# A change to a kernel

A Trainium2 kernel in raw Bass. Each change is traced through the code before it is run; then its result is given, and at the end why.

## The inputs

From the reference program:

~~~python
D_MODEL = 1024
BATCH = 1
SEQ = 256
DEPTH = 2
N_EVEN = (DEPTH + 1) // 2
N_ODD = DEPTH // 2
MLA_HEADS = 8
MLA_Q_RANK = 384
MLA_KV_RANK = 256
MLA_NOPE = 64
MLA_ROPE = 32
MLA_V = 64
MLA_QK = MLA_NOPE + MLA_ROPE
Q_BLOCK = 128
RET_HEADS = 8
RET_DK = 64
RET_DV = 64
RET_CHUNK = 128
RET_DECAY_BASE = 5.0
GLA_HEADS = 4
GLA_DK = 128
GLA_DV = 256
GLA_GATE_RANK = 16
GLA_TAU = 16.0
GLA_CHUNK = 64
D_FF = 2816
CONV_W = 3
ROPE_THETA = 10000.0
EPS = 1e-6
EVEN_SPLIT = (MLA_Q_RANK, MLA_KV_RANK, MLA_ROPE,
              RET_HEADS * RET_DK, RET_HEADS * RET_DK, RET_HEADS * RET_DV, RET_HEADS * RET_DV)
EVEN_IN = MLA_Q_RANK + MLA_KV_RANK + MLA_ROPE + 2 * RET_HEADS * RET_DK + 2 * RET_HEADS * RET_DV
EVEN_OUT = MLA_HEADS * MLA_V + RET_HEADS * RET_DV
ODD_SPLIT = (GLA_HEADS * GLA_DK, GLA_HEADS * GLA_DK, GLA_HEADS * GLA_DV, GLA_HEADS * GLA_DV,
             GLA_GATE_RANK, GLA_GATE_RANK)
ODD_OUT = GLA_HEADS * GLA_DV
GRID_W = 64
CTX_LEN = 256
ATT_HEADS = 8
def setup_inputs(seed=0):
    out = dict(first_inputs(seed))
    for name, value in second_inputs(seed + 1).items():
        if name != "x":
            out[name + "_2"] = value
    return out
def setup_inputs(seed=0):
    import zlib
    import numpy as np
    out = dict(_drawn_inputs(seed))
    spreads = {}
    factors = {'mla_q_norm': 8.0,
     'mla_kv_norm': 8.0,
     'mla_q_head_norm': 8.0,
     'mla_k_head_norm': 8.0,
     'ret_out_norm': 4.107,
     'gla_b_gate_fwd': 3.365,
     'gla_b_gate_bwd': 3.527,
     'gla_out_norm': 3.943,
     'ffn_conv_b': 3.226,
     'norm1_g_2': 7.67,
     'norm2_g_2': 5.42,
     'conv_b_2': 64.0,
     'attn_sink_2': 8.0,
     'g_att_2': 8.0,
     'g_ml_2': 8.0,
     'b_router_2': 6.631,
     'final_g_2': 7.998}
    for name, (base, spread) in spreads.items():
        noise = np.random.default_rng([zlib.crc32(name.encode()), seed]).standard_normal(out[name].shape)
        drawn = base * np.exp(spread * noise) if base else spread * noise
        out[name] = jnp.asarray(drawn.astype(out[name].dtype))
    for name, factor in factors.items():
        out[name] = (out[name] * factor).astype(out[name].dtype)
    return out
~~~

## The kernel

This version passes the check below. Parts that the changes do not touch are left out, as marked.

~~~python
from collections import namedtuple
from contextlib import ExitStack
import numpy as np
import concourse.bass as bass
from concourse import mybir
from concourse.alu_op_type import AluOpType as ALU
ACT = mybir.ActivationFunctionType
AX = mybir.AxisListType
F32 = mybir.dt.float32
I32 = mybir.dt.int32
F32R = mybir.dt.float32r
BF16 = mybir.dt.bfloat16
P = 128
T = 256
TT = T // P
D = 1024
KD = D // P
# ... lines 18 to 21 left out
MH, MQK, MNOPE, MROPE, MV = 8, 96, 64, 32, 64
# ... lines 23 to 29 left out
CAP = 15.0
# ... lines 31 to 36 left out
COLS = {}
NCOLS = 0
for _name, _n in (("mix_even", 8), ("mix_odd", 8), ("ffn", 16), ("conv_w", 132), ("conv_b", 44), ("q_norm", 3),
                  ("kv_norm", 2), ("ret_g", 4), ("gla_g", 8), ("norm1", 16), ("norm2", 16), ("b_mod", 96),
                  ("conv_w2", 40), ("conv_b2", 8), ("g_att", 8), ("g_ml", 8), ("final", 8), ("cond", 16),
                  ("b_gates", 8), ("qh", 1), ("kh", 1)):
    COLS[_name] = NCOLS
    NCOLS += _n
ROWS = {}
NROWS = 0
for _name, _n in (("qh", 96), ("kh", 96), ("theta", 16), ("sink", 16), ("b_router", 8)):
    ROWS[_name] = NROWS
    NROWS += _n
CST = {}
# ... lines 51 to 56 left out
NKEEP = CST["relp"]
# ... lines 58 to 68 left out
def expert_pieces(x):
    up = [[Piece(w, (0, x), r * 512, (r + 1) * 512, j * NM, (j + 1) * NM) for w in ("exp_w1_2", "exp_w3_2")]
          for j in range(NP) for r in range(2)]
    return up + [Piece("exp_w2_2", (0, x), c * 256, (c + 1) * 256, 0, D) for c in range(KF // 2)]
# ... lines 73 to 79 stand in the diff
assert sum(FILL.values()) == MOD_PIECES
ONE = [(0, q) for q in range(4)]
NORM = {"even": ONE, "ffn0": ONE, "odd": ONE, "ffn1": ONE, "n1_0": [(1, q) for q in range(4)] + ONE,
        "n2_0": [(hf, q) for q in range(4) for hf in range(2)], "n1_1": ONE + [(1, q) for q in range(4)],
        "n2_1": ONE, "final": ONE}
ROUTED = 80
MIXED = {"even": 0, "odd": 2, "mix0": 4, "mix1": 8}
def constants():
# ... lines 88 to 107 left out
    ang = np.stack([(tok // 64).astype(np.float32)[:, None] * inv16, (tok % 64).astype(np.float32)[:, None] * inv16], 1)
    axial = np.stack([np.cos(ang), np.sin(ang)], 1)
# ... lines 110 to 127 left out
class Lane:
    def __init__(self, engine, sig, name):
        self.engine, self.sig, self.order, self.steps, self.told = engine, sig, sig(name), 0, {}
    def step(self, ins):
        ins.then_inc(self.order, 1)
        self.steps += 1
        self.engine.wait_ge(self.order, self.steps)
    def tell(self, ins, name):
        ins.then_inc(self.sig(name), 1)
        self.told[name] = self.told.get(name, 0) + 1
        self.engine.wait_ge(self.sig(name), self.told[name])
    def wait(self, name, n):
        self.engine.wait_ge(self.sig(name), n)
def build(nc, A, out):
    ctx = ExitStack()
    with ctx:
        def sb(name, shape, dt=F32):
            return ctx.enter_context(nc.sbuf_tensor(name, shape, dt))
        sems = {}
        def sig(name):
            if name not in sems:
                sems[name] = ctx.enter_context(nc.semaphore(name))
            return sems[name]
        def sb_twice(name, shape):
            at = -(-nc.sbuf_base // 32) * 32
            return sb(name, shape), nc.alloc_sbuf_tensor_at(name + "_r", shape, F32R, offset=at)
        ring, ring_lo = sb_twice("ring", [P, SLOTS, SLOT])
        ring_hi = sb("ring_hi", [P, HIS, SLOT], F32R)
        res = sb("res", [P, 2, KD, T])
# ... lines 157 to 160 left out
        temp = sb("temp", [P, 1024])
        cst = sb("cst", [P, NKEEP])
        cols = sb("cols", [P, NCOLS])
        rows = sb("rows", [P, NROWS])
        mods = sb("mods", [P, 2, 48, 2])
        stat = sb("stat", [P, 96])
        passes = sb("passes", [P, 2], I32)
        ps = ctx.enter_context(nc.psum_tensor("ps", [P, 8, 512], F32))
        def keep(name, n):
            return cst[:, CST[name]:CST[name] + n]
        def col(name, i):
            return cols[:, COLS[name] + i:COLS[name] + i + 1]
        ident, ones = keep("ident", P), keep("ones", P)
        rstds = areaA[:, 10368:10880]
        warm = sb("warm", [P, 1])
# ... lines 176 to 195 left out
        kr = area(temp, 512, TT, MROPE)
        qsq, ksq = area(areaB, 0, TT * MH, MQK), area(areaB, 2048, TT * MH, MNOPE)
        rT = area(spare, 0, 8, T)
        decay = area(extra_f, 0, RH, TT, T)
        sdec = area(areaB, 0, 2, 2, TT * T)
        roT, rsq = area(areaB, 2048, 2, T), area(areaB, 2560, 2, TT * 2, RD)
        ang = area(temp, 0, TT, 48)
# ... lines 203 to 209 stand in the diff
        la = area(areaA, 8256, 2, TT, 512)
        gaT = area(areaA, 10880, T)
        kdT = area(areaB, 0, 2, TT, 512)
        glam = area(areaB, 2048, 6, P)
# ... lines 214 to 249 left out
        before, slots = moe_const[:, 0:P], moe_const[:, P:2 * P]
        xexp = [area(extra, 2048 * i, 2, KD, P) for i in range(2)]
        msil = area(temp, 0, 2, NM)
        mprod = area(temp, 512, 2, NM)
        mturn = area(areaA, 10240, 2, NM)
        combine, taken, rank = (stat[:, 16 * i:16 * i + 16].rearrange("p (t e) -> p t e", t=TT) for i in range(3))
        modrow = area(res[:, 1, :, :].rearrange("p k t -> p (k t)"), 0, 2, 256)
        cond32 = area(res[:, 1, :, :].rearrange("p k t -> p (k t)"), 512, KD, 32)
# ... lines 258 to 268 left out
        first_split = {}
# ... lines 270 to 273 left out
        RET_AT = [5, 7, 9, 11]
# ... lines 275 to 285 left out
        def _(pe):
# ... lines 287 to 501 left out
            def attend_mla():
# ... lines 503 to 528 left out
                def turn_ret(t, g):
                    pe.wait_ge(sig("ret_rope"), g + 1)
                    u = take("ret_T", t, g, bank=2)
                    for j in range(4):
# ... lines 533 to 538 stand in the diff
                    if n + 2 < len(MLA):
                        scores(n + 2)
                    fill(1)
                    turn_p(n)
                    if n:
                        pv(n - 1)
                    if n in RET_AT:
                        turn_ret(*divmod(RET_AT.index(n), 2))
                pv(len(MLA) - 1)
            def attend_pairs(l):
# ... lines 549 to 593 left out
                for n in range(len(hv)):
                    turn_p(n)
                    if n + 2 < len(hv):
                        scores(n + 2)
                    if n >= 2 and n % 2 == 0:
                        pv(n // 2 - 1)
                    if n >= 2 and n % 2 == 1:
# ... lines 601 to 607 stand in the diff
                for m2 in range(2):
                    m = mm(ps[:, u.bank, 2 * m2:2 * m2 + 2], modrow[:, i % 2, m2 * P:(m2 + 1) * P], keep("modsel", 2))
                full(m, u)
            filled = [0]
            def fill(n):
                for i in range(filled[0], filled[0] + n):
                    l, c = divmod(i, MOD_PIECES // 2)
                    v = chunk(Piece("w_mod_2", l, 0, D, c * 256, (c + 1) * 256), SLOT, "p (k c) -> p k c", k=8)
                    u = take("mod", i, bank=7)
                    for half in range(2):
                        for strip in range(4):
                            k = 2 * strip + half
                            m = mm(ps[32 * strip:32 * strip + 32, u.bank, 0:256], cond32[:, k, :], v[:, k, :],
                                   half == 0, half == 1)
                    full(m, u)
                    release_with(u)
# ... lines 624 to 631 stand in the diff
            w = ("w_in_even", 0)
            tokens("even_in", w, 0, 0, 512)
            tokens("even_in", w, 1, 512, EVEN["rq"])
            tokens("even_in", w, 2, EVEN["rq"], EVEN["rk"])
            parts(2, 2, "even")
# ... lines 637 to 644 left out
            tokens("even_in", w, 3, EVEN["rk"], EVEN["rv"])
# ... lines 646 to 654 left out
            tokens("even_in", w, 4, EVEN["rv"], EVEN["rg"])
# ... lines 656 to 664 left out
            tokens("even_in", w, 5, EVEN["rg"], EVEN["end"])
# ... lines 666 to 674 left out
            def ret_scores(p):
                us = [take("ret_s", p, hd, bank=2 * (p % 2) + hd) for hd in range(2)]
                if p == 0:
                    keep_warm(us[0], 4)
                    pe.wait_ge(sig("ret_T"), 4)
                    parts(5, 5, "even")
# ... lines 681 to 1077 left out
                scatter(NE - 1).then_inc(sig("scattered"), 1)
            pe.wait_ge(sig("scattered"), n_passes * 1)
            for u in moe_acc:
                pe.sem_inc(bank_full[u.bank], 1)
# ... lines 1082 to 1091 stand in the diff
                    sp.wait_ge(*chunks[n - SLOTS][2])
                end = at + P * size_of(src)
                sp.dma_start(view, A["stream"][at:end].rearrange("(p n) -> p n", p=P)).then_inc(slot_full[n % SLOTS], 16)
                at = end
            GROUP = NE // 2 * CPE
            def load_expert(group, n):
                e, c = divmod(n, CPE)
                slot = moe["plan"][n][0]
                sp.dma_start(ring[:, slot, :], A["experts"][group * (NE // 2) + e, c, :, :]).then_inc(slot_full[slot], 16)
            def opened(i, n):
                sem, value, per = moe["plan"][n - SLOTS][2]
                sp.wait_ge(sem, i * (per // 2) + value)
                sp.sem_inc(sig("slot_open"), 1)
            for n in range(SLOTS):
                sp.wait_ge(*chunks[moe["chunk"] + n - SLOTS][2])
                load_expert(0, n)
            sp.wait_ge(sig("passes"), 1)
            last = sp.value_load(passes[0:1, 1:2], min_val=1, max_val=3)
            with sp.Fori(0, last) as i:
# ... lines 1111 to 1116 left out
            for i in range(4):
                sp.wait_ge(sig("out_ready"), i + 1)
                sp.dma_start(out[:, 2 * i:2 * i + 2, :], h[:, 0, 2 * i:2 * i + 2, :]).then_inc(sig("out_stored"), 16)
            sp.wait_ge(sig("out_stored"), 64)
# ... lines 1121 to 1127 stand in the diff
                    hf, k = divmod(i, KD)
                    pool.wait_ge(sig("h_hi"), rested[0] + i + 1)
                    pool.tensor_tensor(h_lo[:, hf, k, :], h[:, hf, k, :], h_hi[:, hf, k, :].bitcast(F32),
                                       ALU.subtract).then_inc(sig("h_lo"), 1)
                rested[0] += n * KD
            h_rest(1)
            pool.dma_start(areaA[:, 10560:11072], C[:, CST["relp"]:CST["relp"] + 512]).then_inc(sig("even_loaded"), 16)
            pool.dma_start(areaB[:, 7424:7936], C[:, CST["relm"]:CST["relm"] + 512]).then_inc(sig("even_loaded"), 16)
# ... lines 1136 to 1139 left out
            for d, x in enumerate(("fwd", "bwd")):
                pool.dma_start(wg[GR * d:GR * d + GR, d, :], A[f"gla_w_gate_{x}"][0]).then_inc(sig("gla_const"), 16)
                pool.dma_start(wg[2 * GR:2 * GR + 1, d, :], A[f"gla_b_gate_{x}"]).then_inc(sig("gla_const"), 16)
            def split_hidden(n, src, hi, lo):
# ... lines 1144 to 1146 left out
                pool.tensor_tensor(lo, src, hi.bitcast(F32), ALU.subtract).then_inc(sig("hidden_ready"), 1)
# ... lines 1148 to 1154 left out
            pool.dma_start(res[:, 1, :, :], A["ctxT"]).then_inc(sig("ctx_loaded"), 16)
# ... lines 1156 to 1171 left out
            with pool.Fori(0, n_passes) as i:
                for e in range(NE):
                    for j in range(NP):
# ... lines 1175 to 1180 left out
                        pool.tensor_tensor(lo, mturn[:, n % 2, :], hi.bitcast(F32),
                                           ALU.subtract).then_inc(sig("moe_hidden"), 1)
# ... lines 1183 to 1191 left out
        def evacuate(lane, copy, ahead, first, last, tag, c0, c1, tiles, mine, dst, name):
            for j, a in enumerate(range(c0, c1, 512)):
                b = min(a + 512, c1)
                ahead(min(first + 2 * j + 4, last))
                for t in tiles:
                    if t % 2 == mine:
                        u = look(lane.engine, tag, j, t)
                        ins = copy(dst(t, a - c0, b - c0), ps[:, u.bank, 0:b - a])
# ... lines 1200 to 1215 left out
        def _(act):
            L = Lane(act, sig, "act_step")
            def copy(dst, src):
                return act.activation(dst, src, ACT.Copy)
            added = [0]
            def squares(tag, a=0, b=None):
                steps = NORM[tag]
                for i in range(a, len(steps) if b is None else b):
                    hf, q = steps[i]
                    if tag == "even":
                        L.wait("x_loaded", 16)
                    elif tag == "n1_0" and hf == 1:
                        L.wait("ctx_loaded", 16)
                    else:
                        added[0] += 1
                        L.wait("res_part", added[0])
                    if i >= 2:
                        L.wait("square_used", squares.before + i - 1)
                    L.tell(act.activation(temp[:, 512 * (i % 2):512 * (i % 2) + 512],
                                          res[:, hf, 2 * q:2 * q + 2, :].rearrange("p a b -> p (a b)"), ACT.Square),
                           "square")
                    if i == len(steps) - 1:
                        squares.before += len(steps) - 1
            squares.before = 0
            def preload(function):
                L.step(act.activation(warm[:, :], ones[:, 0:1], function))
            def root(tag, a=0):
                squares(tag, a)
                u, n = look(act, "norm", tag), T * len({hf for hf, _ in NORM[tag]})
                free(L, act.activation(rstds[:, 0:n], ps[:, u.bank, 0:n], ACT.Sqrt, bias=eps, scale=1.0 / D), u,
                     "root_ready")
            def rstd(v, n):
                L.step(act.activation(v, v, ACT.Sqrt, bias=eps, scale=1.0 / n))
            def attend_mla():
                for n, (t, hd) in enumerate(MLA):
# ... lines 1251 to 1254 left out
                    free(L, act.activation(mla_p[:, n % 3, :], ps[:, u.bank, 0:T], ACT.Exp, bias=stat[:, n:n + 1],
                                           scale=MQK ** -0.5, accum_out=stat[:, 16 + n:17 + n]), u, "att_p")
                    fill(1)
                    if n % 2:
# ... lines 1259 to 1266 stand in the diff
            def attend_pairs(l):
                hv = halves(l)
                def copy_pT(n):
# ... lines 1270 to 1272 left out
                    free(L, copy(pair_pT[:, j % 2, 1, 0:hv[n].keys, (n % 2) * P:(n % 2 + 1) * P],
                                 ps[:, u.bank, 0:hv[n].keys * P].rearrange("p (k c) -> p k c", c=P)), u, "pair_pT_act")
                for n, w in enumerate(hv):
                    L.wait("pair_m", 16 * l + n + 1)
                    for hd in range(2):
# ... lines 1278 to 1280 left out
                        free(L, act.activation(pair_p[:, 2 * (n % 2) + hd, 0:w.keys * P], ps[:, u.bank, 0:w.keys * P],
                                               ACT.Exp, bias=pair_neg[:, i:i + 1], scale=AD ** -0.5,
# ... lines 1283 to 1290 left out
                    if n in (2, 3):
                        hi_upto(first_split[f"out{l}"] + n - 1)
                copy_pT(len(hv) - 1)
            def weights_hi(j):
# ... lines 1295 to 1299 left out
                L.tell(copy(ring_hi[:, j % HIS, 0:size], ring[:, n % SLOTS, 0:size]), "weights_hi")
            his, rounded = [0], [0]
            def hi_upto(n):
                while his[0] < n:
                    weights_hi(his[0])
                    his[0] += 1
            def h_rounded(n):
                for i in range(n * KD):
                    hf, k = divmod(i, KD)
                    L.wait("h_raw", rounded[0] + i + 1)
                    L.tell(copy(h_hi[:, hf, k, :], h[:, hf, k, :]), "h_hi")
                rounded[0] += n * KD
            def pairs_hi(tag, fps, gain):
                for fp in fps:
                    u = look(act, tag, "mixT", fp)
                    if gain(2 * fp) is None:
                        L.tell(copy(h_hi[:, 0, 2 * fp:2 * fp + 2, :],
                                    ps[:, u.bank, :].rearrange("p (a b) -> p a b", a=2)), "mixT_hi")
                        continue
                    for f in (2 * fp, 2 * fp + 1):
                        L.tell(act.activation(h_hi[:, 0, f, :], ps[:, u.bank, (f % 2) * T:(f % 2 + 1) * T], ACT.Copy,
                                              scale=gain(f)), "mixT_hi")
            def mixT_hi(tag, tiles, gain):
                for t in tiles:
                    for g in range(2):
                        u = look(act, tag, "mixT", t, g)
                        for j in range(4):
                            f = 4 * g + j
                            dst, src = h_hi[:, t // 2, f, (t % 2) * P:(t % 2 + 1) * P], ps[:, u.bank, j * P:(j + 1) * P]
                            scale = 1.0 if gain(f) is None else gain(f)
                            L.tell(act.activation(dst, src, ACT.Copy, scale=scale), "mixT_hi")
            filled = [0]
            def turned_mod(i):
                l, c = divmod(i, MOD_PIECES // 2)
                u = look(act, "modT", i)
                free(L, copy(mods[:, l, 2 * c:2 * c + 2, :], ps[:, u.bank, 0:4].rearrange("p (a b) -> p a b", a=2)), u)
            def fill(n):
                for i in range(filled[0], filled[0] + n):
                    u = look(act, "mod", i)
                    free(L, copy(modrow[:, i % 2, :], ps[:, u.bank, 0:256]), u, "mod_row")
# ... lines 1340 to 1361 stand in the diff
            hi_upto(j + 4)
            part_copy("even_in", pe_, 0, 0, 512)
            hi_upto(j + 6)
            part_copy("even_in", pe_, 1, 512, EVEN["rq"])
            L.wait("part_dve", PARTS["even_dve"] + 2)
            for t in range(TT):
                for i, (a, n) in enumerate(((0, CQ), (CQ, CKV), (EVEN["kr"], MROPE))):
                    L.step(act.activation(qsq[:, 0:4, :].rearrange("p a b -> p (a b)")[:, 0:n], pe_[:, t, a:a + n], ACT.Square,
# ... lines 1370 to 1373 left out
            hi_upto(j + 8)
            part_copy("even_in", pe_, 2, EVEN["rq"], EVEN["rk"])
            for g in range(3):
                u = look(act, "mla_cT", g)
                for f in range(2 * g, min(2 * g + 2, 5)):
                    gain = col("q_norm", f) if f < 3 else col("kv_norm", f - 3)
                    ins = act.activation(cT[:, f, :], ps[:, u.bank, (f % 2) * T:(f % 2 + 1) * T], ACT.Copy, scale=gain)
                    if f == min(2 * g + 1, 4):
                        free(L, ins, u, "mla_cT")
                    else:
                        L.step(ins)
            hi_upto(j + 10)
            part_copy("even_in", pe_, 3, EVEN["rk"], EVEN["rv"])
            L.wait("latent_scale", 1)
            for half in range(2):
                for t in range(TT):
                    u = look(act, "mla_q", t, half)
                    dst = qh[:, t, 4 * half:4 * half + 4, :].rearrange("p a b -> p (a b)")
                    free(L, act.activation(dst, ps[:, u.bank, 0:384], ACT.Copy, scale=stat[:, t:t + 1]), u)
            L.tell(act.activation(qsq, qh.rearrange("p t h d -> p (t h) d"), ACT.Square), "heads_sq")
            hi_upto(j + 11)
# ... lines 1395 to 1397 left out
            hi_upto(j + 12)
            part_copy("even_in", pe_, 4, EVEN["rv"], EVEN["rg"])
            for half in range(2):
                for t in range(TT):
                    u = look(act, "mla_kv", t, half)
                    dst = kv[:, t, 4 * half:4 * half + 4, :].rearrange("p a b -> p (a b)")
                    free(L, act.activation(dst, ps[:, u.bank, :], ACT.Copy, scale=stat[:, 2 + t:3 + t]), u)
# ... lines 1405 to 1408 left out
            preload(ACT.Silu)
            for t in range(TT):
                u = look(act, "even_in", 5, t)
                free(L, act.activation(pe_[:, t, EVEN["rg"]:EVEN["end"]], ps[:, u.bank, :], ACT.Silu), u, "part_act")
            act.sem_inc(sig("proj_act"), 1)
            preload(ACT.Exp)
            for t in range(TT):
                for g in range(2):
                    u = look(act, "mla", "qT", t, g)
                    free(L, act.activation(qT[0:MQK, 4 * g:4 * g + 4, t * P:(t + 1) * P],
                                           ps[0:MQK, u.bank, :].rearrange("p (a b) -> p a b", a=4), ACT.Copy,
                                           scale=col("qh", 0)[0:MQK, :]), u, "mla_qT")
            attend_mla()
            preload(ACT.Sqrt)
            def ret_oT(p):
                u = look(act, "ret_o", p)
                free(L, copy(roT[:, p % 2, :], ps[:, u.bank, 0:T]), u, "ret_oT")
# ... lines 1426 to 1562 left out
            for l in range(2):
# ... lines 1564 to 1571 left out
                for g in range(4):
                    ins = act.activation(gates[0:4, g, :], ps[32 * g:32 * g + 4, u.bank, :], ACT.Tanh,
                                         bias=cols[0:4, COLS["b_gates"] + 4 * l + g:COLS["b_gates"] + 4 * l + g + 1],
                                         scale=1.0 / CAP)
# ... lines 1576 to 1682 left out
            def expert_hi(i, n):
# ... lines 1684 to 1687 left out
                copy(ring_hi[:, (moe["split"] + n) % HIS, :], ring[:, s, :]).then_inc(sig("weights_hi"), 1)
            def expert_out(e):
                act.activation(yexp[0], ps[:, 2:4, :].rearrange("p a b -> p (a b)"), ACT.Copy,
                               scale=wcur[:, e % 2:e % 2 + 1]).then_inc(sig("yexp_hi"), 1)
# ... lines 1692 to 1727 left out
        def _(dve):
            L = Lane(dve, sig, "dve_step")
            S, TTN, TS, STT = L.step, dve.tensor_tensor, dve.tensor_scalar, dve.scalar_tensor_tensor
            def copy(dst, src):
                return dve.tensor_copy(dst, src)
# ... lines 1733 to 1735 left out
            def norm(n, gain, shift=None, name="h_ready", split=False):
                norms[0] += 1
                rs = rstds[:, 0:n * T]
                L.wait("root_ready", norms[0])
                S(dve.reciprocal(rs, rs))
                for i in range(n * KD):
                    hf, k = divmod(i, KD)
                    if shift:
                        if k % 4 == 0:
                            S(TTN(h[:, hf, k:k + 4, :], res[:, hf, k:k + 4, :],
                                  bc(rs[:, hf * T:(hf + 1) * T], 1, [P, 4, T]), ALU.mult))
                        ins = TS(h[:, hf, k, :], h[:, hf, k, :], gain(hf, k), shift(hf, k), ALU.mult, ALU.add)
                    else:
                        ins = STT(out=h[:, hf, k, :], in0=res[:, hf, k, :], scalar=gain(hf, k),
                                  in1=rs[:, hf * T:(hf + 1) * T], op0=ALU.mult, op1=ALU.mult)
                    if split:
                        L.tell(ins, "h_raw")
                    else:
                        S(ins)
                    if name == "out_ready" and k % 2:
                        dve.sem_inc(sig(name), 1)
                if name != "out_ready":
                    dve.sem_inc(sig(name), 1)
# ... lines 1759 to 1767 left out
            def lo_upto(n):
                while los[0] < n:
                    weights_lo(los[0])
                    los[0] += 1
# ... lines 1772 to 1809 left out
            def attend_pairs(l):
# ... lines 1811 to 1824 left out
                def copy_pT(n):
# ... lines 1826 to 1828 left out
                    free(L, copy(pair_pT[:, j % 2, 0, 0:hv[n].keys, (n % 2) * P:(n % 2 + 1) * P],
                                 ps[:, u.bank, 0:hv[n].keys * P].rearrange("p (k c) -> p k c", c=P)), u, "pair_pT_dve")
                def heads(j):
                    u = look(dve, "pair", l, "o", j)
                    free(L, copy(pair_oT[:, j % 2, :], ps[:, u.bank, 0:T]), u, "pair_oT")
                    sl = slice(4 * j, 4 * j + 4)
                    L.wait("pair_esink", 8 * l + j + 1)
                    S(TTN(pair_den[:, sl], pair_den[:, sl], pair_sink[:, sl], ALU.add))
# ... lines 1837 to 1848 left out
                for n in range(len(hv)):
# ... lines 1850 to 1856 left out
                    if n in (3, 5):
                        lo_upto(first_split[f"out{l}"] + n // 2)
                heads(len(hv) // 2 - 1)
                output(len(hv) // 2 - 1)
            def pairs_lo(tag, fps, gain):
                for fp in fps:
                    u = look(dve, tag, "mixT", fp)
                    if gain(2 * fp) is None:
                        turned[0] += 1
                        L.wait("mixT_hi", turned[0])
                        free(L, TTN(h_lo[:, 0, 2 * fp:2 * fp + 2, :], ps[:, u.bank, :].rearrange("p (a b) -> p a b", a=2),
                                    h_hi[:, 0, 2 * fp:2 * fp + 2, :].bitcast(F32), ALU.subtract), u, "mixT_ready")
# ... lines 1869 to 1871 left out
                    for f in (2 * fp, 2 * fp + 1):
                        ins = STT(out=h_lo[:, 0, f, :], in0=ps[:, u.bank, (f % 2) * T:(f % 2 + 1) * T], scalar=gain(f),
                                  in1=h_hi[:, 0, f, :].bitcast(F32), op0=ALU.mult, op1=ALU.subtract)
# ... lines 1875 to 1878 left out
            def mixT(tag, tiles, gain):
                for t in tiles:
                    for g in range(2):
                        u = look(dve, tag, "mixT", t, g)
                        for j in range(4):
# ... lines 1884 to 1889 left out
                            if gain(f) is None:
                                ins = TTN(h_lo[at], src, hi, ALU.subtract)
                            else:
                                ins = STT(out=h_lo[at], in0=src, scalar=gain(f), in1=hi, op0=ALU.mult,
                                          op1=ALU.subtract)
                            if j < 3:
                                S(ins)
# ... lines 1897 to 1921 stand in the diff
            TWO_PI = 2 * np.pi
            c1 = 6.28125
            c2 = 0.0019350051879882812
            c3 = float(TWO_PI - c1 - c2)
            magic = 1.5 * 2.0 ** 23
            S(TS(angn, ang, float(1 / TWO_PI), None, ALU.mult))
            S(TS(angn, angn, magic, None, ALU.add))
            S(TS(angn, angn, -magic, None, ALU.add))
# ... lines 1930 to 1945 stand in the diff
            def ret_rope(a):
                x = pe_[:, :, a:a + 512].rearrange("p t (h d) -> p t h d", d=RD)
                x1, x2 = x[:, :, :, 0:32], x[:, :, :, 32:64]
                c, s = (bc(w[:, :, 16:48], 2, [P, TT, RH, 32]) for w in (cos, sin))
# ... lines 1950 to 1952 left out
            lo_upto(j + 4)
            part_copy("even_in", pe_, 0, 0, 512)
            lo_upto(j + 6)
            part_copy("even_in", pe_, 1, 512, EVEN["rq"])
# ... lines 1957 to 1959 left out
            small = [area(temp, 576 + 32 * i, TT, 16) for i in range(2)]
            rope(x[:, :, 0:16], x[:, :, 16:32], kr[:, :, 0:16], kr[:, :, 16:32], turns[:, 4], turns[:, 5], small[0], small[1],
                 turns[:, 6], turns[:, 7])
            lo_upto(j + 8)
            part_copy("even_in", pe_, 2, EVEN["rq"], EVEN["rk"])
            L.wait("part_act", PARTS["even_act"] + 3)
            ret_rope(EVEN["rq"])
            lo_upto(j + 10)
            part_copy("even_in", pe_, 3, EVEN["rk"], EVEN["rv"])
# ... lines 1969 to 1971 left out
            S(dve.tensor_reduce(stat[:, 16:32], qsq, AX.X, ALU.add))
            dve.sem_inc(sig("heads_sumsq"), 1)
            lo_upto(j + 11)
# ... lines 1975 to 1979 left out
            t1, t2 = (area(temp, 256 * i, TT, MH, 16) for i in range(2))
            rope(x1, x2, x1, x2, w[0], w[1], t1, t2, w[2], w[3])
            dve.sem_inc(sig("mla_heads"), 1)
            lo_upto(j + 12)
            part_copy("even_in", pe_, 4, EVEN["rv"], EVEN["rg"])
            L.wait("heads_sq", 2)
            S(dve.tensor_reduce(stat[:, 32:48], ksq, AX.X, ALU.add))
            v = stat[:, 32:48].rearrange("p (t h) -> p t h", t=TT)
            S(TTN(v, v, bc(stat[:, 4:6], 2, [P, TT, MH]), ALU.add))
# ... lines 1989 to 1995 left out
            for t in range(TT):
                for g in range(2):
                    u = look(dve, "mla", "kT", t, g)
# ... lines 1999 to 2005 stand in the diff
                if n < 4:
                    for hd in range(2):
                        u = look(dve, "ret_s", n, hd)
# ... lines 2009 to 2011 left out
                        free(L, STT(out=sdec[:, n % 2, hd, :], in0=ps[:, u.bank, :], scalar=RD ** -0.5,
                                    in1=decay[:, 2 * n + hd, :, :].rearrange("p a b -> p (a b)"), op0=ALU.mult,
                                    op1=ALU.mult), u, "ret_sdec")
                if n == 3:
                    pairs_lo("even", (0, 1), lambda f: None)
                if 1 <= n <= 4:
# ... lines 2018 to 2020 left out
                    S(dve.tensor_reduce(stat[:, 4 * p:4 * p + 4], rsq[:, p % 2, :, :], AX.X, ALU.add))
                    dve.sem_inc(sig("heads_sumsq"), 1)
                    if n == 4:
                        lo_upto(first_split["even_out"] + 1)
# ... lines 2025 to 2033 left out
            pairs_lo("even", (2, 3), lambda f: col("ret_g", f - 4))
            def add_out(tag, after):
                for m in range(KD):
                    lo_upto(first_split[tag] + min(m // 2 + 3, 4))
                    if m == KD - 2:
                        lo_upto(first_split[after] + 1)
                    u = look(dve, tag, m)
                    free(L, TTN(res[:, 0, m, :], ps[:, u.bank, 0:T], res[:, 0, m, :], ALU.add), u,
                         "res_part" if m % 2 else None)
                dve.sem_inc(sig("residual"), 1)
            add_out("even_out", "ffn0")
            def modulations():
                L.wait("mod_done", 1)
                bm = cols[:, COLS["b_mod"]:COLS["b_mod"] + 96]
                m = mods[:, :, :, :].rearrange("p l c x -> p (l c) x")
                S(TTN(m, m, bc(bm, 2, [P, 96, 2]), ALU.add))
                for l in range(2):
                    for j, name in ((1, "norm1"), (4, "norm2")):
                        g = cols[:, COLS[name] + 8 * l:COLS[name] + 8 * l + 8]
                        m = mods[:, l, 8 * j:8 * j + 8, :]
                        S(STT(out=m, in0=m, scalar=1.0, in1=bc(g, 2, [P, 8, 2]), op0=ALU.add, op1=ALU.mult))
            def ffn1(l):
                j = first_split[f"ffn{l}"]
                norm(1, lambda hf, k: col("ffn", 8 * l + k), split=True)
                lo_upto(j + 2)
# ... lines 2059 to 2065 left out
                for m in range(KF):
                    u = look(dve, f"ffn{l}", "up", m)
                    x, y = ps[:, u.bank, 0:T], fconv[:, m % 2, 0:T]
                    w = [col("conv_w", (3 * l + i) * KF + m) for i in range(3)]
                    S(TS(y, x, w[1], col("conv_b", KF * l + m), ALU.mult, ALU.add))
                    S(STT(out=y[:, 1:T], in0=x[:, 0:T - 1], scalar=w[0], in1=y[:, 1:T], op0=ALU.mult, op1=ALU.add))
                    L.tell(STT(out=y[:, 0:T - 1], in0=x[:, 1:T], scalar=w[2], in1=y[:, 0:T - 1],
                               op0=ALU.mult, op1=ALU.add), "conv1")
# ... lines 2074 to 2408 left out
            def gathered_share(dst, bank):
                copy(wcur[:, dst:dst + 1], ps[:, bank, T:T + 1]).then_inc(sig("wcur"), 1)
                copy(put_back[:, dst, :], ps[:, bank, 0:T]).then_inc(sig("wcur"), 1)
# ... lines 2412 to 2414 left out
            def expert_lo(i, n):
                s, j = moe["plan"][n][0], moe["split"] + n
                dve.wait_ge(sig("weights_hi"), i * (NE * CPE) + (j + 1))
                TTN(ring_lo[:, s, :], ring[:, s, :], ring_hi[:, j % HIS, :].bitcast(F32),
                    ALU.subtract).then_inc(sig("weights_lo"), 1)
            def expert_out(e):
                STT(out=yexp[1], in0=ps[:, 2:4, :].rearrange("p a b -> p (a b)"), scalar=wcur[:, e % 2:e % 2 + 1],
                    in1=yexp[0].bitcast(F32), op0=ALU.mult, op1=ALU.subtract).then_inc(sig("yexp"), 1)
            n_passes = dve.value_load(passes[0:1, 0:1], min_val=1, max_val=2)
            with dve.Fori(0, n_passes) as i:
# ... lines 2425 to 2431 left out
                for e in range(NE):
# ... lines 2433 to 2436 left out
                    if e == NE - 1:
                        r_ = rank.rearrange("p t e -> p (t e)")
                        TS(r_, r_, -float(P), None, ALU.add).then_inc(sig("rank"), 1)
# ... lines 2440 to 2476 left out
STREAMED = ["w_in_even", "mla_w_uq", "mla_w_ukv", "w_out_even", "w_in_odd", "w_out_odd", "ffn_w_up", "ffn_w_down",
            "w_mod_2", "w_in_2", "w_out_2", "ffn_w1_2", "ffn_w3_2", "ffn_w2_2", "w_router_2"]
SMALL = ["gla_w_gate_fwd", "gla_b_gate_fwd", "gla_w_gate_bwd", "gla_b_gate_bwd"]
def kernel(**inputs):
# ... lines 2481 to 2484 left out
    I = {k: _np.asarray(v) for k, v in inputs.items()}
# ... lines 2486 to 2490 left out
    bg = _np.zeros((P, 8), _np.float32)
# ... lines 2492 to 2499 left out
    rows = [I["mla_q_head_norm"], I["mla_k_head_norm"], I["ret_theta_fwd"], I["ret_theta_bwd"], I["attn_sink_2"],
# ... lines 2501 to 2511 left out
    A, feed = {}, {}
    for name, a in arrays.items():
        feed[f"in_{name}"] = a
        A[name] = nc.dram_tensor(f"in_{name}", a.shape, _mybir.dt.from_np(a.dtype), kind="ExternalInput").ap()
    out = nc.dram_tensor("out_xT", (P, KD, T), F32, kind="ExternalOutput").ap()
    A["stream"] = nc.dram_tensor("in_stream", (sum(I[w].size for w in STREAMED) + 2 * D * (P - 16),), F32, kind="ExternalInput").ap()
# ... lines 2518 to 2521 left out
~~~

## The check

Each version is built for the chip and then run in the instruction-level simulator with its race detector on. The run must end, and the outputs must be finite and agree with the reference within bounds. A version can fail by a data race, a semaphore race, a deadlock, NaN or inf, wrong values, a read of memory that it has not written, or a refusal by the build. The simulator fills memory that was never written with NaN and refuses most reads of bytes that still belong to an earlier tile. The race detector takes semaphore waits and drains, with what follows from them, as order. Queue order serves between TensorE's matmuls and transposes, except in the row-tile case below; on another engine it does not order a compute instruction's write after an earlier compute instruction's read, whatever the distance. It also counts as data races, when nothing orders them, two engines on one PSUM bank and 32-partition quadrant, reads included; two matmuls from different row tiles of one tiling mode into one bank and quadrant; and two Pool instructions in which different Q7 cores both read or both write the same 16 partitions, the cores being counted from each operand's start partition. A wait on an engine's compute instruction covers its earlier compute instructions. Most reads of SBUF or PSUM bytes last written under another tensor's name are refused, padding included.

## Change 1, to the kernel above

~~~diff
--- before.py
+++ after.py
@@ -73,7 +73,7 @@
 PROJ = {"even_in": 1, "odd_in": 2, "q0": 3, "kv0": 4, "mv0": 5, "o0": 6, "q1": 7, "kv1": 8, "mv1": 9, "o1": 10}
 HALVES = [16, 8]
 MOD_PIECES = 48
-FILL = {"start": 3, "attention": 16, "ret": 2, "even_mix": 2, "ffn0": 6, "odd": 1, "gla_gates": 2, "gla": 8,
+FILL = {"attention": 16, "ret": 4, "even_mix": 3, "ffn0": 6, "odd": 1, "gla_gates": 2, "gla": 8,
         "odd_mix": 3, "ffn1": 5}
 FFN_FILL = [range(4, 22, 4), range(4, 18, 4)]
 PARTS = {"even_act": 0, "even_dve": 0, "odd_act": 7, "odd_dve": 5}
@@ -203,7 +203,7 @@
         angn = area(temp, 96, TT, 48)
         sin = area(areaA, 11088, TT, 48)
         cos = area(areaA, 11184, TT, 48)
-        posi = temp[:, 192:194].bitcast(I32)
+        posi = sb("positions", [P, 2], I32)
         posf = temp[:, 194:196]
         po = area(areaA, 0, TT, ODD["end"])
         gqk = area(areaA, 6208, 8, T)
@@ -533,6 +533,7 @@
                         a = EVEN["rq"] + 512 * g + P * j
                         m = pe.transpose(ps[:, u.bank, j * P:(j + 1) * P], pe_[:, t, a:a + P], ident)
                     full(m, u)
+                pe.wait_ge(sig("setup_act"), 2)
                 scores(0)
                 scores(1)
                 for n in range(len(MLA)):
@@ -601,7 +602,7 @@
                         back(n // 2 - 1)
                 pv(len(hv) // 2 - 1)
                 back(len(hv) // 2 - 1)
-            pe.wait_ge(sig("const_loaded"), 48)
+            pe.wait_ge(sig("cst_loaded"), 16)
             def turn_mod(i):
                 pe.wait_ge(sig("mod_row"), i + 1)
                 u = take("modT", i, bank=6)
@@ -624,8 +625,6 @@
                     if i:
                         turn_mod(i - 1)
                 filled[0] += n
-            pe.wait_ge(sig("setup_act"), 1)
-            fill(FILL["start"])
             sum_squares("even")
             first_split["even_in"] = len(splits)
             h_split(1)
@@ -1082,10 +1081,10 @@
             sum_squares("final")
         @block.sync
         def _(sp):
-            sp.dma_start(cst[:, :], A["consts"][:, 0:NKEEP]).then_inc(sig("const_loaded"), 16)
+            sp.dma_start(cst[:, :], A["consts"][:, 0:NKEEP]).then_inc(sig("cst_loaded"), 16)
+            sp.dma_start(res[:, 0, :, :], A["xT"]).then_inc(sig("x_loaded"), 16)
             sp.dma_start(cols[:, :], A["cols"]).then_inc(sig("const_loaded"), 16)
             sp.dma_start(rows[:, :], A["rows"].partition_broadcast(P)).then_inc(sig("const_loaded"), 16)
-            sp.dma_start(res[:, 0, :, :], A["xT"]).then_inc(sig("x_loaded"), 16)
             at = 0
             for n, (src, view, _, _) in enumerate(chunks):
                 if n >= SLOTS:
@@ -1121,7 +1120,7 @@
         @block.gpsimd
         def _(pool):
             C = A["consts"]
-            pool.dma_start(posi, A["pos"]).then_inc(sig("even_loaded"), 16)
+            pool.dma_start(posi[:, :], A["pos"]).then_inc(sig("pos_loaded"), 16)
             rested = [0]
             def h_rest(n):
                 for i in range(n * KD):
@@ -1259,8 +1258,8 @@
                         x = n // 2
                         L.wait("ret_e", x + 1)
                         L.tell(act.activation(decay[:, x, :, :], decay[:, x, :, :], ACT.Exp), "ret_d")
-                    if n in RET_AT:
-                        t, g = divmod(RET_AT.index(n), 2)
+                    if n - 1 in RET_AT:
+                        t, g = divmod(RET_AT.index(n - 1), 2)
                         u = look(act, "ret_T", t, g)
                         free(L, copy(rT[:, 4 * g:4 * g + 4, t * P:(t + 1) * P],
                                      ps[:, u.bank, :].rearrange("p (a b) -> p a b", a=4)), u, "ret_T")
@@ -1340,22 +1339,25 @@
                     if i:
                         turned_mod(i - 1)
                 filled[0] += n
-            act.wait_ge(sig("const_loaded"), 48)
+            act.wait_ge(sig("cst_loaded"), 16)
+            preload(ACT.Sqrt)
+            squares("even")
+            j = first_split["even_in"]
+            hi_upto(j + 1)
+            root("even", 4)
+            hi_upto(j + 2)
+            h_rounded(1)
+            hi_upto(j + 4)
+            L.wait("setup_dve", 2)
+            L.step(act.activation(sin, ang, ACT.Sin))
+            L.tell(act.activation(cos, ang, ACT.Sin, scale=0.5), "setup_act")
+            act.wait_ge(sig("const_loaded"), 32)
             c = cols[:, COLS["cond"]:COLS["cond"] + 16].rearrange("p (k x) -> p k x", x=2)
-            L.wait("setup_dve", 1)
             L.tell(act.activation(cond32[:, :, 0:2], c, ACT.Silu), "setup_act")
             u16 = stat[:, 80:96]
             L.step(act.activation(u16, rows[:, ROWS["theta"]:ROWS["theta"] + 16], ACT.Exp, scale=-float(np.log(2.0))))
             L.tell(act.activation(temp[:, 256:272], u16, ACT.Ln, scale=-1.0, bias=1.0), "setup_act")
-            L.wait("setup_dve", 2)
-            L.step(act.activation(sin, ang, ACT.Sin))
-            L.tell(act.activation(cos, ang, ACT.Sin, scale=0.5), "setup_act")
-            fill(FILL["start"])
-            j = first_split["even_in"]
-            hi_upto(j + 2)
             preload(ACT.Sqrt)
-            root("even")
-            h_rounded(1)
             def part_copy(tag, dst, i, a, b):
                 u = look(act, tag, i, 0)
                 free(L, copy(dst[:, 0, a:b], ps[:, u.bank, 0:b - a]), u, "part_act")
@@ -1897,25 +1899,12 @@
                             else:
                                 free(L, ins, u, "mixT_ready")
             L.tell(dve.memset(cond32, 0.0), "setup_dve")
-            L.wait("const_loaded", 48)
-            neg_sink = rows[:, ROWS["sink"]:ROWS["sink"] + 16]
-            S(TS(neg_sink, neg_sink, -1.0, None, ALU.mult))
-            bg = cols[:, COLS["b_gates"]:COLS["b_gates"] + 8]
-            S(TS(bg, bg, 1.0 / CAP, None, ALU.mult))
-            L.wait("setup_act", 2)
-            u16, ln16 = stat[:, 80:96], temp[:, 256:272]
-            ser, small = temp[:, 272:288], temp[:, 288:304]
-            S(TS(ser, u16, 1.0 / 7, 1.0 / 6, ALU.mult, ALU.add))
-            for n in (5, 4, 3, 2, 1):
-                S(TTN(ser, ser, u16, ALU.mult))
-                S(TS(ser, ser, 1.0 / n, None, ALU.add))
-            S(STT(out=ser, in0=ser, scalar=-1.0, in1=u16, op0=ALU.mult, op1=ALU.mult))
-            S(TS(small, u16, 1.0 / 16, None, ALU.is_lt))
-            S(TTN(ser, ser, ln16, ALU.subtract))
-            S(TTN(ser, ser, small, ALU.mult))
-            S(TTN(u16, ser, ln16, ALU.add))
-            L.wait("even_loaded", 16)
-            S(copy(posf, posi))
+            L.wait("const_loaded", 32)
+            j = first_split["even_in"]
+            lo_upto(j + 1)
+            norm(1, lambda hf, k: col("mix_even", k), split=True)
+            L.wait("pos_loaded", 16)
+            S(copy(posf, posi[:, :]))
             inv = cst[:, CST["inv"]:CST["inv"] + 48]
             for t in range(TT):
                 S(TS(ang[:, t, :], inv, posf[:, t:t + 1], None, ALU.mult))
@@ -1930,16 +1919,30 @@
             for cc in (c1, c2, c3):
                 S(STT(out=ang, in0=angn, scalar=-cc, in1=ang, op0=ALU.mult, op1=ALU.add))
             L.tell(TS(ang, ang, 3.141592, -3.141592, ALU.min, ALU.max), "setup_dve")
-            L.wait("setup_act", 3)
+            neg_sink = rows[:, ROWS["sink"]:ROWS["sink"] + 16]
+            S(TS(neg_sink, neg_sink, -1.0, None, ALU.mult))
+            bg = cols[:, COLS["b_gates"]:COLS["b_gates"] + 8]
+            S(TS(bg, bg, 1.0 / CAP, None, ALU.mult))
+            lo_upto(j + 4)
+            L.wait("setup_act", 1)
             S(TTN(cos, cos, cos, ALU.mult))
             S(TS(cos, cos, -2.0, 1.0, ALU.mult, ALU.add))
             for i, name in enumerate(("qh", "kh")):
                 for n in range(4):
                     g = rows[:, ROWS[name] + MNOPE + 16 * (n // 2):ROWS[name] + MNOPE + 16 * (n // 2) + 16]
                     S(TTN(turns[:, 4 * i + n, :, :], (cos, sin)[n % 2][:, :, 0:16], bc(g, 1, [P, TT, 16]), ALU.mult))
-            j = first_split["even_in"]
-            lo_upto(j + 2)
-            norm(1, lambda hf, k: col("mix_even", k), split=True)
+            L.wait("setup_act", 3)
+            u16, ln16 = stat[:, 80:96], temp[:, 256:272]
+            ser, small = temp[:, 272:288], temp[:, 288:304]
+            S(TS(ser, u16, 1.0 / 7, 1.0 / 6, ALU.mult, ALU.add))
+            for n in (5, 4, 3, 2, 1):
+                S(TTN(ser, ser, u16, ALU.mult))
+                S(TS(ser, ser, 1.0 / n, None, ALU.add))
+            S(STT(out=ser, in0=ser, scalar=-1.0, in1=u16, op0=ALU.mult, op1=ALU.mult))
+            S(TS(small, u16, 1.0 / 16, None, ALU.is_lt))
+            S(TTN(ser, ser, ln16, ALU.subtract))
+            S(TTN(ser, ser, small, ALU.mult))
+            S(TTN(u16, ser, ln16, ALU.add))
             def part_copy(tag, dst, i, a, b):
                 u = look(dve, tag, i, 1)
                 free(L, copy(dst[:, 1, a:b], ps[:, u.bank, 0:b - a]), u, "part_dve")
@@ -1999,7 +2002,7 @@
                     free(L, TS(kT[0:MQK, 4 * g:4 * g + 4, t * P:(t + 1) * P],
                                ps[0:MQK, u.bank, :].rearrange("p (a b) -> p a b", a=4), col("kh", 0)[0:MQK, :], None,
                                ALU.mult), u, "mla_kT")
-            L.wait("even_loaded", 48)
+            L.wait("even_loaded", 32)
             attend_mla()
             L.wait("part_act", PARTS["even_act"] + 7)
             for n in range(6):
~~~

### Trace

1. Hunks, in order.
- FILL: "start" goes, "ret" 2→4, "even_mix" 2→3.
- `posi` becomes tensor `positions`, [P,2] I32, instead of temp[192:194].
- PE attention gains a wait on `setup_act` 2.
- PE's first wait becomes `cst_loaded` 16.
- PE loses its `setup_act` 1 wait and the start fill (banks 7 and 6).
- SP: cst has its own semaphore and the x load moves forward.
- Pool: the positions DMA increments `pos_loaded`.
- ACT attention: the ret_T copy (bank 2) goes one iteration later.
- ACT setup: squares, weight rounding, root and `h_rounded` come before the trigonometry, cond32 and u16.
- DVE setup: the norm comes first, then angles, turns and u16.
- DVE `even_loaded` 48→32.

2. Fill total: 16+4+3+6+1+2+8+3+5 = 48, so `assert sum(FILL.values()) == MOD_PIECES` holds. The sites that use "ret" and "even_mix" are left out on both PE and ACT. Both engines number pieces with their own `filled[0]`, and both start attention at i=0. PE runs `fill(1)` per n, 16 times, and ACT does too. At i=0 `if i:` skips turn_mod on both sides. They match.

3. Counts of `const_loaded`: two DMAs remain, cols and rows, giving 32. DVE waits 32 and ACT waits 32. `cst_loaded` has one DMA, 16; PE and ACT wait 16. `pos_loaded` has one DMA, 16. `even_loaded` keeps relp and relm, 32, the value DVE waits for. Every printed wait is a full total, so no partial DMA count can meet one, as the Trainium skill's DMA page requires. A left-out wait at 48 cannot be excluded from print.

4. Does DVE read cst before it is loaded? It reads `inv` from cst without waiting on `cst_loaded`. The read follows `norm`, whose `L.wait("root_ready", norms[0])` is met by ACT's root, and ACT waited `cst_loaded` 16 earlier. The order follows transitively. The gain `col("mix_even", k)` is read after DVE's own `const_loaded` 32.

5. ACT start. `preload(ACT.Sqrt)` reads ones, part of cst, after its wait. `squares("even")` runs i=0..3 over temp[0:512] and temp[512:1024]; i=2 waits `square_used` 1 and i=3 waits 2. At i=3 `squares.before` becomes 3. Then `root("even", 4)` calls squares with range(4,4), which is empty, so nothing is doubled. `squares.before = 0` runs before the first call. PE's sum_squares needs only cst and the squares.

6. temp bytes. ang is temp[0:96], angn 96:192, posf 194:196, ln16 256:272. Could DVE overwrite squares that PE still reads? DVE writes posf after norm. `root_ready` comes from ACT's Sqrt over the norm bank, which `look(act, "norm", tag)` gates on PE's finished sums. So all PE reads are over. ACT writes ln16 later on ACT itself, after the same look. The DVE rope temporaries at temp 0.. come after DVE's waits on `setup_act` 1 and 3, hence after ACT's reads of ang and writes of ln16. Closed.

7. `setup_dve` and `setup_act` values. DVE: memset of cond32 gives 1, clamped ang gives 2. ACT waits 2, writes sin, then cos gives `setup_act` 1; Silu into cond32 gives 2; Ln gives 3. DVE waits 1 before squaring cos and 3 before ln16. PE waits 2 before scores(0), thus before its first fill. The rest of cond32 was zeroed before value 1 of `setup_dve`, covered by ACT's wait for 2. The changed numbering is consistent.

8. Deadlock at the start? j = 0. ACT: squares, hi 0, root, hi 1, h_rounded, hi 2 and 3, wait `setup_dve` 2. DVE: lo 0 (needs hi 0), norm (needs root), angles, `setup_dve` 2, lo 1..3, wait `setup_act` 1. Between lo 0 and `setup_dve` 2 DVE waits only on root and positions. If HIS is small, hi 2 or 3 waits for PE to finish piece 0 or 1. PE then needs h_lo, which Pool derives from h_hi already told, and lo 1, which DVE issues without needing ACT beyond hi 1. Two 2048-element pieces make a 512-column group, so pieces 0..3 belong to the first two token groups. No cycle appears, though HIS itself is not printed.

9. areaA neighbours. rstds is 10368:10880 and relp's DMA writes 10560:11072, an overlap. Pool issues that DMA after `h_rest(1)`, whose last wait is on the last h_hi, which waits for the last h_raw, the last read of rs. sin 11088:11184 and cos 11184:11280 start beyond 11072, so writing them later does not touch relp. The place of `turns` is not printed, but it was already live throughout the projections.

10. Does anything read u16 on the strength of norm having run? That order is now reversed: u16 is finished after norm. The printed users are ACT's Ln and DVE's series, and `even_loaded` is awaited right before DVE's `attend_mla()`. Pool's lines 1136 to 1139 are left out. What is printed puts the decay consumer on DVE, after u16 in its own stepped order.

11. rows and cols. DVE writes the sink columns of rows and b_gates of cols while ACT may read theta and cond. The column ranges are disjoint. DVE's qh/kh gains come after the rows load.

12. ret_T. PE turns at n=5,7,9,11 into bank 2; ACT now copies at n=6,8,10,12, all below 16, and indices 0..3 stay right. PE's take at n=7 needs ACT's free at n=6, which needs, among others, PE's fill at n=6 and earlier scores. The one dangerous case is that scores or another attention unit uses bank 2: PE's scores(n+2) at n=6 would wait for ACT, while ACT waits in fill for PE's later fill. Those banks are in the left-out lines 503 to 528. The fixed `bank=2`, with mod on 7 and modT on 6, suggests a reserved bank. ret_scores waits `ret_T` 4, reached at n=12.

13. Fill chunks and the ring. Dropping three starting chunks makes the stream begin with even_in, and `chunk` records the order itself. Four ret and three even_mix pieces lie ahead of even_out, while DVE asks `lo_upto(first_split["even_out"] + 1)` at n==4. With a very short ring that could block, but SLOTS is not printed.

14. Space and operands. `positions` adds 8 bytes per partition, padded to a little more. `copy(posf, posi[:, :])` is an int32-to-fp32 VectorE copy in SBUF, legal, of bytes written by the Pool DMA under that name. Silu, Exp, Ln and Sin need table switches only. The total cannot be formed.

15. Weighing. No printed line yields a fault. The riskiest new access is DVE's write into temp for posf and ang after the squares; `L.wait("root_ready", norms[0])` closes it. Remaining doubt is a deadlock from bank 2 or from ring look-ahead with the extra fills, then an unseen consumer of u16. The forecast is that the version passes.

Verdict before the run: it passes the check (chance of passing: 73 in 100).

### Result

The version passed the check. It also gave the right result on a Trainium2 chip.

## Why change 1 passed

A near version failed with a semaphore race:

~~~text
SemaphoreRace: Pool (I-18237) increments semaphore 196:even_loaded from 16 to 32 and is not ordered after DVE (I-24313)'s wait for it >= 16, which can be met by Pool (I-18220) (incremented it to 16) and also by this update: on hardware the wait may pass after either.
~~~

From that version to this one:

~~~diff
--- before.py
+++ after.py
@@ -1121,5 +1121,5 @@
         def _(pool):
             C = A["consts"]
-            pool.dma_start(posi[:, :], A["pos"]).then_inc(sig("even_loaded"), 16)
+            pool.dma_start(posi[:, :], A["pos"]).then_inc(sig("pos_loaded"), 16)
             rested = [0]
             def h_rest(n):
@@ -1904,5 +1904,5 @@
             lo_upto(j + 1)
             norm(1, lambda hf, k: col("mix_even", k), split=True)
-            L.wait("even_loaded", 16)
+            L.wait("pos_loaded", 16)
             S(copy(posf, posi[:, :]))
             inv = cst[:, CST["inv"]:CST["inv"] + 48]
@@ -2003,5 +2003,5 @@
                                ps[0:MQK, u.bank, :].rearrange("p (a b) -> p a b", a=4), col("kh", 0)[0:MQK, :], None,
                                ALU.mult), u, "mla_kT")
-            L.wait("even_loaded", 48)
+            L.wait("even_loaded", 32)
             attend_mla()
             L.wait("part_act", PARTS["even_act"] + 7)
~~~

The easiest break is the semaphore for the positions load, because the change moves `norm(1, ...)` ahead of the wait that guards `S(copy(posf, posi[:, :]))`. In the kernel before the change, DVE waited `even_loaded` 16 first and only then ran the norm. Pool's relp DMA follows `h_rest(1)`, which waits on `h_hi`. ACT raises `h_hi` only after DVE's `h_raw`, so the increment to 32 was ordered behind that wait.

With the norm first, `h_rest(1)` can finish while DVE is still short of the wait. The near version kept the positions DMA on `even_loaded`. Its message says that Pool's increment "from 16 to 32" is not ordered after DVE's "wait for it >= 16". I-18220 is likely the positions DMA, I-18237 the relp DMA and I-24313 the wait `L.wait("even_loaded", 16)`.

The rule is that an update which a wait did not count, but which could also meet it, must be ordered after the wait or after the increments that the wait counted. Here the relp increment was ordered after neither. The skill's DMA page gives the chip's side: DMAs sharing a semaphore can fill each other's count before the first has landed.

This version gives the positions `pos_loaded`, with one printed increment of 16 and a wait for 16. That leaves relp and relm on `even_loaded`, awaited at their full 32.

The trace in hindsight. Step 3 decided it: `pos_loaded` has one DMA and `even_loaded` is awaited at its total of 32. Step 9 found that relp is issued after the last `h_raw`, but used this only for the memory overlap. No step tied it to the norm now preceding the positions wait, and step 15 ranked a temp write as riskiest instead. Steps 8, 10, 12 and 13 rested partly on left-out lines (HIS, Pool lines, banks, SLOTS), and step 8's piece grouping was a guess. The pass settles their doubts for the simulator, and the correct chip run shows no hang in that run.

To carry over. When a block that releases another engine is moved ahead of a wait on a partial DMA count, check whether that engine can now issue the next increment of the same semaphore before the wait, without that increment being ordered after the ones that the wait counts. A semaphore of its own, awaited at its full total, removes that ambiguity.
